# A change to a kernel

A Trainium2 kernel in raw Bass. Each change is traced through the code before it is run; then its result is given, and at the end why.

## The inputs

From the reference program:

~~~python
D_MODEL = 1024
BATCH = 1
SEQ = 2048
DEPTH = 2
CHUNK = 64
EPS = 1e-6
NEG_INF = -1e30
S5_WIDTH = D_MODEL // 2
S5_GROUP = 16
S5_GROUPS = S5_WIDTH // S5_GROUP
S5_STATE = 64
S5_DT_MIN = 1e-3
S5_DT_MAX = 1e-1
SWA_HEAD_DIM = 64
SWA_HEADS = (D_MODEL // 2) // SWA_HEAD_DIM
SWA_KV_HEADS = 2
SWA_GROUP = SWA_HEADS // SWA_KV_HEADS
SWA_WIDTH = SWA_HEADS * SWA_HEAD_DIM
SWA_KV_WIDTH = SWA_KV_HEADS * SWA_HEAD_DIM
SWA_WINDOW = 128
WIN_CHUNKS = SWA_WINDOW // CHUNK
KEY_BLOCK = WIN_CHUNKS * CHUNK
T5_BUCKETS = 32
T5_MAX_DIST = SWA_WINDOW
EVEN_IN = 2 * S5_WIDTH + 2 * SWA_WIDTH + 2 * SWA_KV_WIDTH
EVEN_MIX = S5_WIDTH + SWA_WIDTH
GLA_HEADS = 4
GLA_DK = D_MODEL // 8
GLA_DV = D_MODEL // 4
GLA_K_WIDTH = GLA_HEADS * GLA_DK
GLA_V_WIDTH = GLA_HEADS * GLA_DV
GLA_GATE_RANK = 16
GLA_TAU = 16.0
ODD_IN = 2 * GLA_K_WIDTH + 2 * GLA_V_WIDTH + GLA_GATE_RANK
ODD_MIX = GLA_V_WIDTH
N_EVEN = (DEPTH + 1) // 2
N_ODD = DEPTH // 2
~~~

The reference program's inputs, by name, type and shape:

~~~text
x: float32 [1, 2048, 1024]
norm_w: float32 [2, 1024]
final_norm: float32 [1024]
rel_bias_table: float32 [32, 8]
ev_w_in: float32 [1, 1024, 2304]
ev_w_out: float32 [1, 1024, 1024]
s5_lam_re: float32 [1, 32, 64]
s5_lam_im: float32 [1, 32, 64]
s5_log_dt: float32 [1, 32]
s5_b_re: float32 [1, 32, 64, 16]
s5_b_im: float32 [1, 32, 64, 16]
s5_c_re: float32 [1, 32, 16, 64]
s5_c_im: float32 [1, 32, 16, 64]
s5_d: float32 [1, 512]
s5_w_glu: float32 [1, 512, 512]
s5_b_glu: float32 [1, 512]
swa_sinks: float32 [1, 8]
od_w_in: float32 [1, 1024, 3088]
od_w_out: float32 [1, 1024, 1024]
gla_w_a2: float32 [1, 16, 512]
gla_b_a: float32 [1, 512]
gla_norm: float32 [1, 1024]
~~~

## The kernel

This version passes the check below. Parts that the changes do not touch are left out, as marked.

~~~python
import math
from collections import namedtuple
from contextlib import ExitStack
import numpy as np
import concourse.bass as bass
from concourse import mybir
F32 = mybir.dt.float32
F32R = mybir.dt.float32r
ALU = mybir.AluOpType
ACT = mybir.ActivationFunctionType
AX_X = mybir.AxisListType.X
ds = bass.ds
LN_EXP = "natural_log_exp_and_others"
EXP_TANH = "exp_and_others"
P = 128
SEQ = 2048
D = 1024
KT = D // P
NT = SEQ // P
BLK = 512
# ... lines 21 to 32 left out
CHUNK = 64
# ... lines 34 to 39 left out
NREL = KEYS + CHUNK - 1
# ... lines 41 to 44 left out
RANK = 16
# ... lines 46 to 66 left out
        self.eng, self.sem, self.base, self.n, self.i, self.per = eng, sem, 0, 0, None, 0
# ... lines 68 to 84 left out
class Core:
# ... lines 86 to 98 left out
    def sem(self, name):
        self.allocated.append(self.nc.alloc_semaphore(name=self.tag + name))
        return self.allocated[-1]
# ... lines 102 to 106 left out
        at = lambda name, off, shape, dt=F32: nc.alloc_sbuf_tensor_at("glu_" + name, shape, dt, offset=base + int(off * 1024))
# ... lines 108 to 121 left out
GLU_AT = (2, 3, 0, 1)
GLU_W = 3
# ... lines 124 to 160 left out
def even_layer(nc, c, prm, scr, ht_hi, ht_lo, cst, base, glu, banks):
# ... lines 162 to 194 left out
    at = lambda name, off, shape, dt=F32: nc.alloc_sbuf_tensor_at("ev_" + name, shape, dt, offset=base + int(off * K1))
# ... lines 196 to 202 left out
    eps, half = halfs[:, 0:1], halfs[:, 1:2]
# ... lines 204 to 257 left out
    bank, acc, pair_of_banks = banks[0:5], banks[5:8], banks[8]
# ... lines 259 to 283 left out
    (v_done, v_swapped, z_ready, z_swapped, pz_ready, y_done, squared, arg_ready, tanh_done, g_ready) = (c.sem("s5_" + n) for n in (
        "v_done", "v_swapped", "z_ready", "z_swapped", "pz_ready", "y_done", "squared", "arg_ready", "tanh_done", "g_ready"))
    g_st = c.sems("s5_g_st", 2)
    (set_in, dist_in, dist_ready, dist_sb, dist_out, bias_in, achain, s_done, m_ready, e_done, r_ready, p_ready, p_turned,
     pt_ready, v_turned, v_ready, o_done, o_read) = (c.sem("at_" + n) for n in (
        "set_in", "dist_in", "dist_ready", "dist_sb", "dist_out", "bias_in", "chain", "s_done", "m_ready", "e_done",
        "r_ready", "p_ready", "p_turned", "pt_ready", "v_turned", "v_ready", "o_done", "o_read"))
# ... lines 291 to 295 left out
    def sync(sp):
# ... lines 297 to 393 left out
        def load_bias(pair):
# ... lines 395 to 397 left out
            for kv in range(2):
                h = 4 * kv + 2 * pr + jp
                at_ = h * CHUNK * NREL + CHUNK - 1
                rows = scr["dist"][at_:at_ + CHUNK * (NREL - 1)].rearrange("(q m) -> q m", q=CHUNK)
# ... lines 402 to 421 left out
        def load_gate(b):
            for k in range(4):
                sp.wait_ge(stored[k], 16 * (4 * G_GB // 4 - 4))
            at_ = cols(GLU_AT[b])
# ... lines 426 to 519 left out
    def gpsimd(pool):
# ... lines 521 to 570 left out
        def cos_sin(r):
# ... lines 572 to 581 left out
            split = lambda ap: ap.rearrange("p g (a b) -> p g a b", a=16)
# ... lines 583 to 603 left out
    def scalar(act):
# ... lines 605 to 621 left out
        def split(g):
            act.wait_ge(w_in[min(g, 2)], 16 * max(g - 1, 1))
            if g >= 2:
                act.wait_ge(acc_full, last_of[g - 2] + 1)
            a.copy(w_hi[g % 2][:], raw_of(g)).then_inc(w_hi_done, 1)
# ... lines 627 to 789 left out
    def vector(dve):
# ... lines 791 to 800 left out
        def lower(t):
            for h in range(2):
                dve.wait_ge(hi_done, 2 * t + h + 1)
                sl = (slice(None), slice(4 * h, 4 * h + 4), slice(t * P, (t + 1) * P))
                d.tensor_tensor(ht_lo[sl], x_pt[2 * (t % 2) + h], ht_hi.ap().bitcast(F32)[sl],
                                ALU.subtract).then_inc(lo_done, 1)
# ... lines 807 to 915 left out
        def split(g):
            dve.wait_ge(w_hi_done, g + 1)
            d.tensor_tensor(w_lo[g % 2][:], raw_of(g), w_hi[g % 2].ap().bitcast(F32), ALU.subtract).then_inc(w_ready, 1)
        def silu(n):
            r = silu_of(n)
            dve.wait_ge(th_done, r + 1)
            dve.wait_ge(stored[n % 4], 16 * (n // 4 - 4))
            d.scalar_tensor_tensor(stage[:, n % 4], th[:], 1.0, acc[n % 3], ALU.add, ALU.mult).then_inc(acc_free, 1)
# ... lines 924 to 1219 left out
def gates_output_odd(nc, c, prm, scr, out, ht_hi, ht_lo, ht_hi_at, ht_lo_at, cst, base, glu, bank, carried, first_layer):
    N_Q = 12
    N_IT = 2 * N_Q
    N_SLOT = 4 * N_IT + 2
    R_Q = 8
    GB = 2 * P
    NBLK = SEQ // GB
# ... lines 1227 to 1234 stand in the diff
    N_GATE = GH * NB
    NP = 7
    PRODUCTS = (("A11", "B11"), ("S2", "T2"), ("S3", "T3"), ("A12", "B21"), ("S1", "T1"), ("A22", "T4"), ("S4", "B22"))
# ... lines 1238 to 1241 left out
    S_ORDER = ("S1", "S2", "S4", "S3")
    EV_ORDER = ("U2", "U3", "U4", "C21", "C22", "C12")
    H_AT = {"B11": (0, 0), "T1": (0, 1), "B21": (4, 0), "B22": (4, 1), "T2": (0, 2), "T3": (4, 2), "T4": (0, 3)}
    H_FIRST_HI = ("B11", "B21", "T2", "T3", "T1", "T4", "B22")
    H_FIRST_LO = ("B11", "T3", "T1", "T2", "B21", "T4", "B22")
# ... lines 1247 to 1254 stand in the diff
    WF_HOME = ("B11", "T2", "T3", "B21")
    WF_LOAD_AT = {93: (0, 1), 94: (2, 3)}
    def target(it, role):
        q, half = it % N_Q, it // N_Q
# ... lines 1259 to 1264 left out
    def step(s):
        for half, at_ in enumerate(GLA_AT):
            if at_ <= s < at_ + n_pair // 2:
                return n_pair // 2 * half + s - at_
        return None
    def place(m):
# ... lines 1271 to 1280 stand in the diff
    raw_hi, raw_lo = glu.raw_hi, glu.raw_lo
    g_hi, g_lo, g_raw = glu.g_hi, glu.g_lo, glu.g_raw
# ... lines 1283 to 1292 left out
    eps, half, dec = small[:, 24:25], small[:, 25:26], small[:, 26:30].rearrange("p (a t) -> p a t", a=2)
# ... lines 1294 to 1302 left out
    w_sum = {"S1": at("w_sum1", 72, [P, 4, P])[:], "S4": at("w_sum4", 74, [P, 4, P])[:],
             "S2": at("w_sum2", 66, [P, 4, P])[:], "S3": at("w_sum3", 70, [P, 4, P])[:]}
    w_from = {"A11": w_raw[:, 0, 0:4], "A12": w_raw[:, 0, 4:8], "A21": w_raw[:, 1, 0:4], "A22": w_raw[:, 1, 4:8], **w_sum}
    rows_of = lambda t, o: t[:, H_AT[o][0]:H_AT[o][0] + 4, cols(H_AT[o][1])]
# ... lines 1307 to 1317 stand in the diff
    reset = at("gl_reset", 10, [P, GB])
    cum, e1, e2 = at("gl_cum", 11, [P, GB]), at("gl_exp", 12, [P, GB]), at("gl_exp_neg", 13, [P, GB])
# ... lines 1320 to 1327 left out
    m_on = [at("mf_o0", 52, [P, KT, P]), at("mf_o1", 0, [P, KT, P])]
    m_sil = [at("mf_gate0", 56, [P, KT, P]), at("mf_gate1", 4, [P, KT, P])]
# ... lines 1330 to 1344 left out
    pt = [bank[2].rearrange("p (k t) -> p k t", k=4), bank[3].rearrange("p (k t) -> p k t", k=4)]
    ps_kvatt = bank[2].rearrange("p (k t) -> p k t", k=4)
    ps_kv, ps_att = ps_kvatt[:, 0:3], ps_kvatt[:, 3]
    both = [bank[6 + j].rearrange("p (k t) -> p k t", k=2) for j in range(2)]
# ... lines 1349 to 1362 stand in the diff
        carried[n] for n in ("cum_done", "exp_done", "qk", "s_parts", "kv_done"))
    (att_ready, att_ready_0), (kv_ready, kv_ready_0), (o_done, o_done_0), (st_done, st_done_0), (state_ready, state_ready_0) = (
        carried[n] for n in ("att_ready", "kv_ready", "o_done", "st_done", "state_ready"))
    (ss_done, ss_done_0), (var_done, var_done_0), (rstd_done, rstd_done_0), (on_ready, on_ready_0), (t_done, t_done_0) = (
        carried[n] for n in ("ss_done", "var_done", "rstd_done", "on_ready", "t_done"))
    ot_done, ot_done_0 = carried["ot_done"]
    g_in, ga_in, att_in, gg_done, am_done = glu.g_in, glu.ga_in, glu.att_in, glu.gg_done, glu.am_done
    g_hi_done, g_lo_done, wg_lo_done, half_b = glu.g_hi_done, glu.g_lo_done, glu.w_lo_done, glu.half_b
    (glu_full, g_copied, tanh_glu, mixf_done, mix_hi_done, mix_lo_done, att_hi_done, att_lo_done) = (c.sem("glu_" + n) for n in (
        "full", "g_copied", "tanh", "mixf_done", "mix_hi_done", "mix_lo_done", "att_hi_done", "att_lo_done"))
    (wo_in, wo_in_0), (wf_in, wf_in_0), (mix_in, mix_in_0), (xf_in, xf_in_0), (f_stored, f_stored_0) = (
        carried[n] for n in ("wo_in", "wf_in", "mix_in", "xf_in", "f_stored"))
# ... lines 1375 to 1378 left out
    (o_turned, o_turned_0), (to_hi, to_hi_0), (h_lo_done, h_lo_done_0), (o_full, o_full_0), (x1_done, x1_done_0) = (
        carried[n] for n in ("o_turned", "to_hi", "to_lo", "o_full", "x1_done"))
# ... lines 1381 to 1384 left out
    (wf_hi_done, wf_hi_done_0), (wf_ready, wf_ready_0), (mul_done, mul_done_0), (fn_in, fn_in_0) = (
        carried[n] for n in ("wf_hi_done", "wf_ready", "mul_done", "fn_in"))
# ... lines 1387 to 1392 left out
    product_no = lambda it, w: p_done_0 + NP * it + W_OPS.index(w) + 1
# ... lines 1394 to 1400 stand in the diff
    def sync(sp):
        def load_w(i):
            if i:
                sp.wait_ge(w_ready, w_ready_0 + 1 + w_no(i - 1, "A22"))
                sp.wait_ge(s_added, s_no(i - 1, "S3"))
# ... lines 1406 to 1414 stand in the diff
            k = ROLES.index(role)
            sp.dma_start(target(it, role), out_of[role]).then_inc(stored[k], 16)
# ... lines 1417 to 1434 left out
        def store_sums(k):
            sp.wait_ge(hb_summed, 4 * k + 4)
            kb, t = piece(k)
            sp.dma_start(scr["hb"][4:8, :, kb, t].rearrange("o p t -> p o t"), tb_out[k % 2][:]).then_inc(hb_stored[k % 2], 16)
        def load_h(o):
            it = N_Q - 1
            sp.wait_ge(p_done, product_no(it, W_OPS[H_OPS.index(o)]))
            for j in range(2):
                sp.wait_ge(hb_stored[j], sums_no(N_TB - 2 + j))
            k = H_OPS.index(o)
            sp.dma_start(h_raw[o], scr["hb"][HB.index(o)]).then_inc(h_in[k], 16)
        def load_x4(i):
            h, at_ = place(2 * i)
            ii = at_ // 2
            half, b = divmod(ii // 2, 2)
# ... lines 1450 to 1456 stand in the diff
            gate_no = 8 * half + 4 * b + h
            sp.wait_ge(la_stored[gate_no % 2], la_stored_0[gate_no % 2] + 16 * (gate_no // 2 + 1))
            for role in (("C12", "C22") if b else ("C11", "C21")):
                k = ROLES.index(role)
                sp.wait_ge(stored[k], stored_0[k] + 16 * (N_Q * half + 2 * h + 2))
            sp.dma_start(x4[:, i % 2], scr["heads"][h, 0:5].rearrange("l p t -> p l t")[:, :, ii * GB:(ii + 1) * GB]
                         ).then_inc(x_in[i % 2], 16)
        def store_ot(i):
            h, at_ = place(2 * i)
            ii = at_ // 2
            sp.wait_ge(ot_done, ot_done_0 + (2 * i + 2))
# ... lines 1468 to 1513 left out
        def load_ga(b):
            at_ = cols(GLU_AT[b])
            sp.dma_start(raw_lo[:, 0:4, at_], scr["ga"].rearrange("g p t -> p g t")[:, :, at_]).then_inc(ga_in[b], 16)
        def load_att(b):
            if b == GLU_W:
                sp.wait_ge(glu_full, N_GLU)
            sp.dma_start(raw_lo[:, 4:8, cols(b)], scr["att"].rearrange("g p t -> p g t")[:, :, cols(b)]).then_inc(att_in[b], 16)
            sp.dma_start(raw_hi[:, 4:8, cols(b)], scr["gb"].rearrange("g p t -> p g t")[:, :, cols(b)]).then_inc(att_in[b], 16)
        def load_wo(k):
# ... lines 1523 to 1531 left out
            else:
                for to, at_ in ((0, S5_W + (k - 4) * DH), (DH, S5_W + k * DH)):
                    sp.dma_start(wo_raw[k][to:to + DH], w[at_:at_ + DH, :]).then_inc(wo_in[k], 16)
# ... lines 1535 to 1545 left out
            sp.dma_start(scr["x1"][t * P:(t + 1) * P, :], xo[m % 2][:]).then_inc(x1_stored[m % 2], 16)
        load_g(2)
        load_ga(2)
        load_ga(3)
        load_att(0)
        load_wo(0)
        load_wo(1)
        sp.wait_ge(gg_done, 4)
        sp.wait_ge(g_lo_done, 2)
        load_wo(2)
        load_g(3)
        with nc.allow_non_contiguous_dma(reason="small parameters"):
            sp.dma_start(norm_col, prm["norm_w"][1].rearrange("(k p) -> p k", p=P)).then_inc(mid_in, 16)
            sp.dma_start(ga_b, prm["gla_b_a"][0].rearrange("(h d) -> d h", h=GH)).then_inc(prm_in, 16)
            sp.dma_start(wn, prm["gla_norm"][0].rearrange("(k p) -> p k", p=P)).then_inc(prm_in, 16)
# ... lines 1561 to 1580 left out
        for h in range(GH):
            for at_ in (2 * RANK * h, 2 * RANK * h + RANK):
                sp.dma_start(w2[at_:at_ + RANK], prm["gla_w_a2"][0][:, h * DK:(h + 1) * DK]).then_inc(prm_in, 16)
        for j in range(2):
            sp.wait_ge(x1_stored[j], x1_stored_0[j] + 16 * (NT // 2))
        sp.wait_ge(hn_done, hn_done_0 + NT)
# ... lines 1587 to 1593 stand in the diff
            if j == 0 and 0 < it + 1 < N_IT:
                load_w(it + 1)
# ... lines 1596 to 1610 stand in the diff
            if s >= 3 and even(step(s - 3)):
                store_ot(step(s - 3) // 2)
            for o in H_LOAD_AT.get(s, ()):
# ... lines 1614 to 1628 left out
            if s == 95:
                load_xf(0)
                load_xf(1)
                sp.dma_start(fn, prm["final_norm"].rearrange("(o q n) -> o q n", o=1, q=2).broadcast_to([P, 2, BLK])
                             ).then_inc(fn_in, 16)
        store_out(N_IT - 1, "C21")
        store_out(N_IT - 1, "C12")
        load_mix(2)
        for t in range(NT):
            if t + 3 < NT:
                load_mix(t + 3)
            for q in range(2):
                part = slice(q * BLK, (q + 1) * BLK)
                sp.wait_ge(y_done, y_done_0 + 2 * t + q + 1)
                sp.dma_start(out[t * P:(t + 1) * P, part], xt[t % 2][:, q]).then_inc(f_stored[t % 2], 16)
# ... lines 1644 to 1647 left out
    def gpsimd(pool):
        g = nc.gpsimd
        g.memset(eps, EPS).then_inc(made, 1)
        g.memset(half, -0.5).then_inc(made, 1)
        pool.wait_ge(made, 2)
        def gate_g(b):
            j = GLU_BUF[b]
            pool.wait_ge(g_in[j], 64)
            pool.wait_ge(ga_in[b], 16)
            for k in range(4):
                ga = by_step(raw_lo[:, k, cols(GLU_AT[b])])
                g.tensor_tensor(ga, ga, in_steps(g_raw[j][k // 2][:, k % 2]), ALU.mult).then_inc(gg_done, 1)
# ... lines 1660 to 1663 left out
        def inverse_out(m):
            j = m % 2
            pool.wait_ge(osq_done, osq_done_0 + m + 1)
            g.tensor_tensor(ovar[:, j:j + 1], oss[:, j:j + 1], eps, ALU.add).then_inc(ovar_done, 1)
            pool.wait_ge(ovar_done, ovar_done_0 + m + 1)
            g.tensor_tensor(orstd[:, j:j + 1], ovar[:, j:j + 1], half, ALU.pow).then_inc(orstd_done, 1)
        gate_g(1)
# ... lines 1671 to 1677 stand in the diff
            if m == 3:
# ... lines 1679 to 1681 left out
        def spread(i):
            s = i % 2
            pool.wait_ge(qk, qk_0 + (4 * (i + 1)))
            if i >= 2:
                pool.wait_ge(kv_done, kv_done_0 + (2 * i - 2))
                pool.wait_ge(o_done, o_done_0 + (2 * i - 2))
                pool.wait_ge(state_ready, state_ready_0 + (2 * i - 2))
# ... lines 1689 to 1698 left out
        def weight_sum(i, o):
            prev = i - 1
            if o == "S1":
                pool.wait_ge(w_in[i % 2], 16 * (i // 2 + 1))
                if i:
                    pool.wait_ge(w_ready, w_ready_0 + 1 + w_no(prev, "S1"))
                g.tensor_tensor(w_from["S1"], w_from["A21"], w_from["A22"], ALU.add).then_inc(s_added, 1)
            if o == "S2":
                if i:
                    pool.wait_ge(p_done, product_no(prev, "S2"))
                pool.wait_ge(s_added, s_no(i, "S1"))
                g.tensor_tensor(w_from["S2"], w_from["S1"], w_from["A11"], ALU.subtract).then_inc(s_added, 1)
            if o == "S4":
                if i:
                    pool.wait_ge(w_ready, w_ready_0 + 1 + w_no(prev, "S4"))
                pool.wait_ge(s_added, s_no(i, "S2"))
                g.tensor_tensor(w_from["S4"], w_from["A12"], w_from["S2"], ALU.subtract).then_inc(s_added, 1)
            if o == "S3":
                if i:
                    pool.wait_ge(p_done, product_no(prev, "S3"))
                g.tensor_tensor(w_from["S3"], w_from["A11"], w_from["A21"], ALU.subtract).then_inc(s_added, 1)
        def sums_of_half(k):
# ... lines 1721 to 1725 left out
            g.tensor_tensor(t1, b12, b11, ALU.subtract).then_inc(hb_summed, 1)
            g.tensor_tensor(t3, b22, b12, ALU.subtract).then_inc(hb_summed, 1)
            pool.wait_ge(hb_summed, 4 * k + 1)
# ... lines 1729 to 1740 stand in the diff
                inverse(step(s - 1))
            if even(step(s + 2)):
                spread(step(s + 2) // 2)
            if it + 1 < N_IT:
                for o in {1: ("S1", "S2", "S4"), 2: ("S3",)}.get(j, ()):
# ... lines 1746 to 1754 stand in the diff
            g.tensor_tensor(fvar[:, j:j + 1], fss[:, j:j + 1], eps, ALU.add).then_inc(f_var, 1)
            pool.wait_ge(f_sq, f_sq_0 + 2 * t + 2)
            pool.wait_ge(f_var, f_var_0 + 2 * t + 1)
            g.tensor_tensor(fvar[:, j:j + 1], fvar[:, j:j + 1], fss_b[:, j:j + 1], ALU.add).then_inc(f_var, 1)
            pool.wait_ge(f_var, f_var_0 + 2 * t + 2)
            g.tensor_tensor(frstd[:, j:j + 1], fvar[:, j:j + 1], half, ALU.pow).then_inc(f_rstd, 1)
    def scalar(act):
# ... lines 1762 to 1792 left out
        def upper_wo(k):
            act.wait_ge(wo_in[k], wo_in_0[k] + (16 if k < 4 else 32))
            s.mul(wo_hi[k][:], wo_raw[k][:], out_scale(k)).then_inc(wo_hi_done, 1)
# ... lines 1796 to 1823 left out
        def upper_second(o):
            act.wait_ge(h_in[H_OPS.index(o)], h_in_no(o))
            s.copy(h_hi[o], h_raw[o]).then_inc(h_hi_done, 1)
        def split(i, o):
            if o in S_ORDER:
                act.wait_ge(s_added, s_no(i, o))
            else:
                act.wait_ge(w_in[i % 2], 16 * (i // 2 + 1))
            if i:
                act.wait_ge(p_done, product_no(i - 1, o))
            elif o in spare:
                act.wait_ge(o_full, o_full_0 + NT)
            else:
                act.wait_ge(wo_free, wo_free_0 + 2)
            s.copy(w_hi[o], w_from[o]).then_inc(w_hi_done, 1)
        act.wait_ge(half_b, 1)
        for i in range(N_GLU):
            tanh_of(i)
            if i:
                upper_mix(i - 1)
            if i == 11:
# ... lines 1845 to 1852 stand in the diff
        act.wait_ge(low_in, low_in_0 + 16)
        s.copy(w_low[:, :, 0:RANK], low_raw[:])
# ... lines 1855 to 1870 stand in the diff
        split(0, "S1")
        split(0, "A22")
        s.preload_act_table_set(LN_EXP)
        def gate(k):
            j, h = k % 2, k % GH
            act.wait_ge(z_ps, k + 1)
            if k == N_GATE // 2:
                act.wait_ge(o_done, o_done_0 + n_pair // 2)
            if k >= 2:
                act.wait_ge(la_done, k - 1)
            s.activation(ge[:, j], ps_z[h], ACT.Abs, bias=ga_b[:, h:h + 1]).then_inc(abs_done, 1)
            act.wait_ge(abs_done, k + 1)
            s.activation(ge[:, j], ge[:, j], ACT.Exp, scale=-1.0).then_inc(e_done, 1)
            act.wait_ge(e_done, k + 1)
            s.activation(ge[:, j], ge[:, j], ACT.Ln, bias=1.0).then_inc(l_done, 1)
# ... lines 1886 to 1892 left out
        def copy_kv(m):
# ... lines 1894 to 1896 left out
            if m == 0:
                for j in range(2):
                    act.wait_ge(hb_stored[j], sums_no(N_TB - 2 + j))
            s.copy(kv[:, m % 2], ps_kv).then_inc(kv_ready, 1)
        def square(m):
            j = m % 2
            act.wait_ge(state_ready, state_ready_0 + m + 1)
            if m >= 2:
                act.wait_ge(t_done, t_done_0 + m - 1)
            s.activation(on[:, j], ps_o[j], ACT.Square, scale=DV ** -0.5,
                         accum_out=ss[:, j:j + 1]).then_inc(ss_done, 1)
        def norm(m):
# ... lines 1909 to 1923 stand in the diff
                act.wait_ge(ev_done, ev_no(it - 1, "U4"))
# ... lines 1925 to 1927 left out
            s.copy(u_sum[:], acc_of(it)["C11"]).then_inc(u_copied, 1)
        def take_c11(it):
            act.wait_ge(p_done, product_no(it, "A12"))
            if it:
# ... lines 1932 to 1937 stand in the diff
                act.wait_ge(f_full, f_full_0 + 2 * t - 2)
            if t == 0:
                act.wait_ge(p_done, product_no(N_IT - 1, "S2"))
            s.copy(m_hi[t % 2][:], m_on[t % 2][:]).then_inc(m_hi_done, 1)
        act.wait_ge(prm_in, 176)
        for s_ in range(N_SLOT):
            it, j = divmod(s_, 4)
            if s_ and step(s_ - 1) is not None:
# ... lines 1946 to 1964 stand in the diff
                    split(it, o)
                if j and it + 1 < N_IT:
                    split(it + 1, o)
            if j == 0 and it < N_IT:
                copy_first(it)
            if s_ == 0:
# ... lines 1971 to 1996 stand in the diff
            if t + 2 < NT:
                split_mix(t + 2)
    def vector(dve):
        v = nc.vector
        def split(i, o):
            dve.wait_ge(w_hi_done, w_hi_done_0 + w_no(i, o))
            if o == "S2":
                dve.wait_ge(s_added, s_no(i, "S4"))
            v.tensor_tensor(w_lo[o], w_from[o], w_hi[o].bitcast(F32), ALU.subtract).then_inc(w_ready, 1)
# ... lines 2006 to 2021 left out
        def lower_first(o):
            dve.wait_ge(h_hi_done, H_FIRST_HI.index(o) + 1)
            v.tensor_tensor(h_lo[o], h_raw[o], h_hi[o].bitcast(F32), ALU.subtract).then_inc(h_lo_done, 1)
        def lower_second(o):
            dve.wait_ge(h_hi_done, NP + H_SECOND.index(o) + 1)
            v.tensor_tensor(h_lo[o], h_raw[o], h_hi[o].bitcast(F32), ALU.subtract).then_inc(h_lo_done, 1)
# ... lines 2028 to 2032 left out
        def combine(it, o):
            acc = acc_of(it)
            role = {"U3": "C22", "U4": "C12"}.get(o, o)
# ... lines 2036 to 2039 left out
            if o in ("U3", "U4"):
                dve.wait_ge(p_done, product_no(it, "S3" if o == "U3" else "S1"))
                dve.wait_ge(ev_done, ev_no(it, "U2"))
                ops = (out_of[role], acc["U3" if o == "U3" else "C22"], u_sum[:])
            if o == "C21":
                dve.wait_ge(p_done, product_no(it, "A22"))
                dve.wait_ge(ev_done, ev_no(it, "U3"))
                ops = (out_of["C21"], acc["C21"], out_of["C22"])
            if o == "C22":
                dve.wait_ge(ev_done, ev_no(it, "C21"))
                ops = (out_of["C22"], acc["C22"], out_of["C22"])
            if o == "C12":
                dve.wait_ge(p_done, product_no(it, "S4"))
                dve.wait_ge(ev_done, ev_no(it, "U4"))
                ops = (out_of["C12"], acc["C12"], out_of["C12"])
            if o in ("U3", "U4", "C21") and it:
# ... lines 2056 to 2064 stand in the diff
            if k == N_GATE // 2:
                dve.wait_ge(o_done, o_done_0 + n_pair // 2)
            if k >= 2:
                dve.wait_ge(la_stored[j], la_stored_0[j] + 16 * (k // 2))
            v.tensor_scalar(gm[:, j], ps_z[h], ga_b[:, h:h + 1], 0.0, ALU.add, ALU.min).then_inc(m_done, 1)
        def gate_log(k):
            j = k % 2
            dve.wait_ge(l_done, k + 1)
            dve.wait_ge(m_done, k + 1)
            v.tensor_tensor(gm[:, j], gm[:, j], ge[:, j], ALU.subtract).then_inc(la_done, 1)
        def cumulate(i):
# ... lines 2076 to 2080 left out
                dve.wait_ge(exp_done, exp_done_0 + (2 * i))
            v.tensor_tensor_scan(cum[:], reset[:], x4[:, i % 2, 2], 0.0, ALU.mult, ALU.add).then_inc(cum_done, 1)
# ... lines 2083 to 2088 stand in the diff
                dve.wait_ge(s_parts, s_parts_0 + (4 * (i - 1)))
            v.scalar_tensor_tensor(qg[:, s], x4[:, s, 0], DK ** -0.5, e1[:], ALU.mult, ALU.mult).then_inc(qk, 1)
# ... lines 2091 to 2131 left out
        def lower_mix(i):
            b, q = divmod(i, 4)
            dve.wait_ge(mix_hi_done, i + 1)
            at_ = cols(GLU_AT[b])
# ... lines 2136 to 2142 left out
        def lower_wo(k):
            dve.wait_ge(wo_hi_done, wo_hi_done_0 + k + 1)
            v.scalar_tensor_tensor(wo_lo[k][:], wo_raw[k][:], out_scale(k), wo_hi[k].ap().bitcast(F32), ALU.mult,
                                   ALU.subtract).then_inc(wo_lo_done, 1)
        def residual(m):
# ... lines 2148 to 2150 left out
            for q in range(2):
                half_row = slice(q * BLK, (q + 1) * BLK)
                v.tensor_tensor(xo[j][:, half_row], out_acc[2 * j + q], xo[j][:, half_row], ALU.add).then_inc(x1_done, 1)
# ... lines 2154 to 2157 left out
        for i in range(N_GLU):
            mixed(i)
            if i:
                lower_mix(i - 1)
            for k in ((0,), (1, 2), (3,), ())[i % 4] if i < 12 else ():
# ... lines 2163 to 2170 stand in the diff
        dve.wait_ge(low_hi_done, low_hi_done_0 + 1)
        for r in range(2):
# ... lines 2173 to 2175 left out
        for m in range(NT - 1):
# ... lines 2177 to 2180 left out
            if m == 11:
                sum_first("T3")
                sum_first("T1")
                sum_first("T2")
            for o in {12: ("B11", "T3"), 13: ("T1",)}.get(m, ()):
                lower_first(o)
# ... lines 2187 to 2198 stand in the diff
        v.memset(reset[:], 1.0).then_inc(made, 1)
        dve.wait_ge(made, 3)
        v.memset(reset[:].rearrange("p (c t) -> p c t", t=CHUNK)[:, :, 0:1], 0.0).then_inc(made, 1)
# ... lines 2202 to 2208 stand in the diff
            v.tensor_tensor(m_lo[j][:], m_on[j][:], m_hi[j].ap().bitcast(F32), ALU.subtract).then_inc(m_lo_done, 1)
        dve.wait_ge(prm_in, 176)
        for s in range(N_SLOT):
# ... lines 2212 to 2214 left out
            if it < N_IT:
                for o in {1: ("U2",), 2: ("U3",), 3: ("U4", "C21", "C22")}.get(j, ()):
                    combine(it, o)
            for half in range(2):
# ... lines 2219 to 2261 stand in the diff
        gated(1)
        lower(1)
        dve.wait_ge(fn_in, fn_in_0 + 16)
        for t in range(NT):
            j = t % 2
            dve.wait_ge(xf_in[j], xf_in_0[j] + 16 * (t // 2 + 1))
            for q in range(2):
                dve.wait_ge(f_full, f_full_0 + 2 * t + q + 1)
                v.tensor_tensor(xt[j][:, q], facc[2 * j + q], xt[j][:, q], ALU.add).then_inc(x_done, 1)
# ... lines 2271 to 2277 left out
    def tensor(pe):
        ident = cst["ident"]
        def product(it, q):
            w, h = PRODUCTS[q]
# ... lines 2282 to 2291 stand in the diff
                pe.wait_ge(ev_done, ev_no(it - 1, ("U3", "C22", "C21", None, "C12")[q]))
            if q == 3:
                pe.wait_ge(u_copied, it + 1)
            if q == 5:
                pe.wait_ge(ev_done, ev_no(it, "U2"))
            if q == 6:
                pe.wait_ge(c11_done, it + 1)
# ... lines 2299 to 2304 left out
        def low_part(half, b, o, first_, last_):
            pe.wait_ge(h_lo_done, h_lo_no(half, o))
# ... lines 2307 to 2319 left out
        def gate_products(i):
# ... lines 2321 to 2329 left out
            at_ = GLU_W * BLK + q * P
# ... lines 2331 to 2338 left out
        def out_products(m):
            j = m % 2
            t = slice(m * P, (m + 1) * P)
            if m % 4 == 0:
                pe.wait_ge(mix_lo_done, 4 * GLU_AT.index(m // 4) + 4)
                pe.wait_ge(att_lo_done, m // 4 + 1)
            if m == 0:
                pe.wait_ge(g_lo_done, 2 + 12)
            if m == 1:
                pe.wait_ge(mix_lo_done, N_GLU)
            if m >= 2:
                pe.wait_ge(x1_done, x1_done_0 + 2 * m - 2)
            for k in range(KT):
                if m == 0:
                    pe.wait_ge(wo_lo_done, wo_lo_done_0 + k + 1)
                for r, (x, w) in enumerate(((ht_hi, wo_hi), (ht_lo, wo_hi), (ht_hi, wo_lo))):
                    for q in range(2):
                        mm = pe.matmul(out_acc[2 * j + q], x[:, k, t], w[k][:, q * BLK:(q + 1) * BLK],
                                       start=(k == 0 and r == 0), stop=(k == KT - 1 and r == 2))
# ... lines 2358 to 2370 left out
        def gates(b):
# ... lines 2372 to 2383 left out
            for h in range(GH):
                rows = slice(2 * RANK * h, 2 * RANK * (h + 1))
# ... lines 2386 to 2480 left out
def hybrid_trunk(nc, prm, out):
# ... lines 2482 to 2494 left out
    with ExitStack() as ctx:
# ... lines 2496 to 2504 left out
        pair_of_banks = ctx.enter_context(nc.psum_tensor("score_banks", [P, 2, BLK], F32))
# ... lines 2506 to 2553 left out
~~~

## The check

Each version is built for the chip and then run in the instruction-level simulator with its race detector on. The run must end, and the outputs must be finite and agree with the reference within bounds. A version can fail by a data race, a semaphore race, a deadlock, NaN or inf, wrong values, a read of memory that it has not written, or a refusal by the build. The simulator fills memory that was never written with NaN and refuses most reads of bytes that still belong to an earlier tile. The race detector takes semaphore waits and drains, with what follows from them, as order. Queue order serves between TensorE's matmuls and transposes, except in the row-tile case below; on another engine it does not order a compute instruction's write after an earlier compute instruction's read, whatever the distance. It also counts as data races, when nothing orders them, two engines on one PSUM bank and 32-partition quadrant, reads included; two matmuls from different row tiles of one tiling mode into one bank and quadrant; and two Pool instructions in which different Q7 cores both read or both write the same 16 partitions, the cores being counted from each operand's start partition. A wait on an engine's compute instruction covers its earlier compute instructions. Most reads of SBUF or PSUM bytes last written under another tensor's name are refused, padding included.

## Change 1, to the kernel above

~~~diff
--- before.py
+++ after.py
@@ -1227,8 +1227,8 @@
     PAIRS = NT
     HALF = PAIRS // 2
     n_pair = GH * PAIRS
-    GLA_AT = (17, 64)
-    GATE_AT = (4, 51)
+    GLA_AT = (13, 59)
+    GATE_AT = (3, 51)
     LOW_AT = ((1, 2), (50, 50))
     N_TB = 8
     TB_AT = 3
@@ -1247,8 +1247,6 @@
     H_LOAD_AT = {45: ("B11", "T2"), 46: ("T3", "B21"), 47: ("T4", "T1"), 48: ("B22",)}
     H_SPLIT_AT = {46: ("B11",), 47: ("T2", "T3"), 48: ("B21", "T4"), 49: ("T1",), 50: ("B22",)}
     H_SECOND = ("B11", "T2", "T3", "B21", "T4", "T1", "B22")
-    H_LO_POOL = ("T3", "T4")
-    H_LO_DVE = ("B11", "T2", "B21", "T1", "B22")
     HB = ("B11", "B12", "B21", "B22", "T1", "T2", "T3", "T4")
     ROLES = ("C11", "C22", "C21", "C12")
     FINAL_BANKS = (0, 1, 4, 5)
@@ -1271,10 +1269,8 @@
         half, r = divmod(m, n_pair // 2)
         return r // HALF, HALF * half + r % HALF
     def gates_at(s):
-        return [8 * half + s - at_ for half, at_ in enumerate(GATE_AT) if 0 <= s - at_ < 8]
+        return [8 * half + 2 * (s - at_) + n for half, at_ in enumerate(GATE_AT) if 0 <= s - at_ < 4 for n in range(2)]
     even = lambda m: m is not None and m % 2 == 0
-    is_r = lambda it: 0 <= it < N_IT and it % N_Q >= R_Q
-    sil_no = lambda it, role: 4 * ((it // N_Q) * (N_Q - R_Q) + it % N_Q - R_Q) + ROLES.index(role)
     N_GLU = 4 * NB
     K1 = 1024
     at = lambda name, off, shape, dt=F32: nc.alloc_sbuf_tensor_at("odd_" + name, shape, dt, offset=base + int(off * K1))
@@ -1307,11 +1303,10 @@
     h_hi, h_lo = ({o: rows_of(t, o) for o in H_AT} for t in (ht_hi, ht_lo))
     h_raw = {o: rows_of(raw_lo, o) for o in H_AT}
     turned_at = (raw_hi[:, 0:4, cols(1)], raw_hi[:, 4:8, cols(1)])
-    tb_in = [at(f"hb_in{j}", (20, 4)[j], [P, 4, BLK // 2]) for j in range(2)]
+    tb_in = [at(f"hb_in{j}", (20, 6)[j], [P, 4, BLK // 2]) for j in range(2)]
     tb_out = [at(f"hb_out{j}", 24 + 4 * j, [P, 4, BLK // 2]) for j in range(2)]
     stage = at("stage", 34, [P, 4, BLK])
     out_of = {r: stage[:, k] for k, r in enumerate(ROLES)}
-    tanh = at("gate_tanh", 42, [P, BLK])
     u_sum = at("u_sum", 48.5, [P, BLK])
     fn = raw_lo[:, 0:2, cols(3)]
     x4 = at("gl_in", 0, [P, 2, 5, GB])
@@ -1349,14 +1344,15 @@
     ps_o, ps_s = [t[:, 0] for t in both], [t[:, 1] for t in both]
     ps_t = bank[3][:, 0:2 * P].rearrange("p (k t) -> p k t", k=2)
     ps_z = [bank[b] for b in (2, 3, 6, 7)]
+    m_th = [(bank[2], bank[3]), (bank[6], bank[7])]
     facc = [bank[b] for b in FINAL_BANKS]
     w_in = c.sems("w_in", 2)
-    (u_copied, c11_done, s_added, h_hi_done, hb_summed, h_lo_pool, low_full, low_free) = (c.sem(n) for n in (
-        "u_copied", "c11_done", "s_added", "h_hi_done", "hb_summed", "h_lo_pool", "low_full", "low_free"))
+    (u_copied, c11_done, s_added, h_hi_done, hb_summed, low_full, low_free) = (c.sem(n) for n in (
+        "u_copied", "c11_done", "s_added", "h_hi_done", "hb_summed", "low_full", "low_free"))
     (h_in, h_in_0), (hb_stored, hb_stored_0), (h_summed, h_summed_0) = (
         carried[n] for n in ("h_in", "hb_stored", "h_summed"))
-    (prm_in, made, z_ps, abs_done, e_done, l_done, m_done, la_done, tanh_done, sil_done) = (c.sem(n) for n in (
-        "prm_in", "made", "z_ps", "abs_done", "e_done", "l_done", "m_done", "la_done", "tanh_done", "sil_done"))
+    (prm_in, made, z_ps, abs_done, e_done, l_done, m_done, la_done, tanh_done, half_done) = (c.sem(n) for n in (
+        "prm_in", "made", "z_ps", "abs_done", "e_done", "l_done", "m_done", "la_done", "tanh_done", "half_done"))
     (w_hi_done, w_hi_done_0), (w_ready, w_ready_0), (p_done, p_done_0), (ev_done, ev_done_0), (x_in, x_in_0) = (
         carried[n] for n in ("w_hi_done", "w_ready", "acc_full", "acc_free", "x_in"))
     (cum_done, cum_done_0), (exp_done, exp_done_0), (qk, qk_0), (s_parts, s_parts_0), (kv_done, kv_done_0) = (
@@ -1394,7 +1390,7 @@
     ev_no = lambda it, o: ev_done_0 + len(EV_ORDER) * it + EV_ORDER.index(o) + 1
     w_no = lambda it, w: NP * it + W_ORDER.index(w) + 1
     s_no = lambda it, w: 4 * it + S_ORDER.index(w) + 1
-    h_lo_no = lambda half, o: h_lo_done_0 + (NP + H_LO_DVE.index(o) if half else H_FIRST_LO.index(o)) + 1
+    h_lo_no = lambda half, o: h_lo_done_0 + (NP + H_SECOND.index(o) if half else H_FIRST_LO.index(o)) + 1
     h_in_no = lambda o: h_in_0[H_OPS.index(o)] + 16 * (N_TB // 2 if H_OPS.index(o) < 2 else 0) + 16
     turned_no = lambda j: hb_stored_0[j] + 32 * 4
     sums_no = lambda k: turned_no(k % 2) + 16 * (k // 2 + 1)
@@ -1406,9 +1402,7 @@
             q = i % N_Q
             sp.dma_start(w_raw[:], prm["od_w_in"][2 * q:2 * q + 2].rearrange("g p k n -> p g k n")).then_inc(w_in[i % 2], 16)
         def store_out(it, role):
-            if is_r(it):
-                sp.wait_ge(sil_done, sil_no(it, role) + 1)
-            elif role == "C11":
+            if role == "C11":
                 sp.wait_ge(c11_done, it + 1)
             else:
                 sp.wait_ge(ev_done, ev_no(it, role))
@@ -1450,7 +1444,7 @@
             if i >= 2:
                 sp.wait_ge(kv_done, kv_done_0 + (2 * i - 2))
                 sp.wait_ge(qk, qk_0 + (4 * (i - 1)))
-            if i == 0:
+            if i == 1:
                 sp.wait_ge(hb_summed, 4 * N_TB)
             if i % (n_pair // 4) == 0:
                 sp.wait_ge(z_ps, 8 * half + 8)
@@ -1587,7 +1581,7 @@
         sp.dma_start(causal[:], prm["causal"]).then_inc(prm_in, 16)
         for s in range(N_SLOT):
             it, j = divmod(s, 4)
-            for k in gates_at(s - 2):
+            for k in gates_at(s - 1):
                 b, h = divmod(k, GH)
                 sp.wait_ge(la_done, k + 1)
                 sp.dma_start(scr["heads"][h, 2][:, b * BLK:(b + 1) * BLK], gm[:, k % 2]).then_inc(la_stored[k % 2], 16)
@@ -1596,15 +1590,12 @@
             if s == 0:
                 store_turned(NT - 1)
             before = it - 1
-            if j == 3 and it < N_IT and not is_r(it):
+            if j == 3 and it < N_IT:
                 store_out(it, "C11")
             if j == 0 and before >= 0:
-                for role in (("C11",) if is_r(before) else ("C21", "C22")):
-                    store_out(before, role)
+                store_out(before, "C21")
+                store_out(before, "C22")
             if j == 1 and before >= 0:
-                store_out(before, "C22" if is_r(before) else "C12")
-            if j == 2 and is_r(before) and s < N_SLOT:
-                store_out(before, "C21")
                 store_out(before, "C12")
             if even(step(s + 4)):
                 load_x4(step(s + 4) // 2)
@@ -1671,7 +1662,7 @@
         gate_g(2)
         gate_att(0)
         gate_g(3)
-        for m in range(NT):
+        for m in range(NT - 1):
             inverse_out(m)
             if m == 0:
                 gate_att(1)
@@ -1729,12 +1720,12 @@
             g.tensor_tensor(t2, b22, t1, ALU.subtract).then_inc(hb_summed, 1)
             pool.wait_ge(hb_summed, 4 * k + 3)
             g.tensor_tensor(t4, b21, t2, ALU.subtract).then_inc(hb_summed, 1)
-        def lower_second(o):
-            pool.wait_ge(h_hi_done, NP + H_SECOND.index(o) + 1)
-            g.tensor_tensor(h_lo[o], h_raw[o], h_hi[o].bitcast(F32), ALU.subtract).then_inc(h_lo_pool, 1)
         pool.wait_ge(wo_free, wo_free_0 + 2)
-        for o in S_ORDER:
-            weight_sum(0, o)
+        weight_sum(0, "S1")
+        weight_sum(0, "S2")
+        inverse_out(NT - 1)
+        weight_sum(0, "S4")
+        weight_sum(0, "S3")
         for s in range(N_SLOT):
             it, j = divmod(s, 4)
             if s and step(s - 1) is not None:
@@ -1746,9 +1737,6 @@
                     weight_sum(it + 1, o)
             if 0 <= s - TB_AT < N_TB:
                 sums_of_half(s - TB_AT)
-            for o in H_SPLIT_AT.get(s, ()):
-                if o in H_LO_POOL:
-                    lower_second(o)
         for t in range(NT):
             j = t % 2
             pool.wait_ge(f_sq, f_sq_0 + 2 * t + 1)
@@ -1845,8 +1833,8 @@
                 upper_att(0)
             for k in ((0,), (1, 2), (3,), ())[i % 4] if i < 12 else ():
                 split_g(1 + i // 4, k)
-            if i in (5, 7, 9, 11, 13):
-                upper_wo((i - 5) // 2)
+            if i in (6, 8, 10, 12, 14):
+                upper_wo((i - 6) // 2)
         upper_mix(N_GLU - 1)
         for k in range(5, KT):
             upper_wo(k)
@@ -1855,16 +1843,17 @@
         s.copy(w_low[:, :, 2 * RANK:3 * RANK], low_raw[:]).then_inc(low_hi_done, 1)
         act.wait_ge(mid_in, mid_in_0 + 16)
         for m in range(NT):
+            if m == NT - 1:
+                split(0, "A11")
             if m:
                 upper_out(m - 1)
             if m == NT - 1:
-                split(0, "A11")
+                split(0, "S2")
             square_out(m)
             if m in (1, 4, 7):
                 upper_att((m + 2) // 3)
             for o in {9: ("B11",), 10: ("B21",), 12: ("T2", "T3"), 13: ("T1",)}.get(m, ()):
                 upper_first(o)
-        split(0, "S2")
         upper_first("T4")
         split(0, "A12")
         split(0, "S3")
@@ -1909,15 +1898,6 @@
             j = m % 2
             act.wait_ge(rstd_done, rstd_done_0 + m + 1)
             s.activation(on[:, j], ps_o[j], ACT.Copy, scale=rstd[:, j:j + 1]).then_inc(on_ready, 1)
-        def silu_tanh(it, role):
-            r = sil_no(it, role)
-            if role == "C11":
-                act.wait_ge(c11_done, it + 1)
-            else:
-                act.wait_ge(ev_done, ev_no(it, role))
-            if r >= 1:
-                act.wait_ge(sil_done, r)
-            s.activation(tanh[:], out_of[role], ACT.Tanh, scale=0.5).then_inc(tanh_done, 1)
         def copy_first(it):
             act.wait_ge(p_done, product_no(it, "A11"))
             if it:
@@ -1932,6 +1912,16 @@
                 k = ROLES.index("C11")
                 act.wait_ge(stored[k], stored_0[k] + 16 * it)
             s.copy(out_of["C11"], acc_of(it)["C11"]).then_inc(c11_done, 1)
+        def mix_tanh(t):
+            j = t % 2
+            act.wait_ge(mix_in[j], mix_in_0[j] + 32 * (t // 2 + 1))
+            if t < 2:
+                act.wait_ge(ot_done, ot_done_0 + n_pair)
+            else:
+                act.wait_ge(mul_done, mul_done_0 + t - 1)
+            for h in range(2):
+                s.activation(m_th[j][h].rearrange("p (k t) -> p k t", k=4), m_sil[j][:, 4 * h:4 * h + 4], ACT.Tanh, scale=0.5
+                             ).then_inc(tanh_done, 1)
         def split_mix(t):
             act.wait_ge(mul_done, mul_done_0 + t + 1)
             if t >= 2:
@@ -1946,19 +1936,13 @@
                 square(step(s_ - 1))
             if j == 2 and it < N_IT:
                 take_c11(it)
-            if j == 0 and is_r(it - 1):
-                silu_tanh(it - 1, "C22")
-            if j == 1 and is_r(it - 1):
-                silu_tanh(it - 1, "C21")
             if even(step(s_ + 2)):
                 exps(step(s_ + 2) // 2)
             if s_ and step(s_ - 1) is not None:
                 norm(step(s_ - 1))
             if step(s_ + 1) is not None:
                 copy_kv(step(s_ + 1))
-            if s_ == GATE_AT[1] + 8:
-                s.preload_act_table_set(EXP_TANH)
-            if s_ == GATE_AT[0] + 8:
+            if s_ in (GATE_AT[0] + 4, GATE_AT[1] + 4):
                 s.preload_act_table_set(EXP_TANH)
             for o in W_SPLIT_AT[j]:
                 if j == 0 and it < N_IT:
@@ -1971,26 +1955,28 @@
                 upper_out(NT - 1)
             if s_ == 1:
                 upper_first("B22")
-            if j == 1 and is_r(it - 1):
-                silu_tanh(it - 1, "C12")
-            if j == 3 and is_r(it):
-                silu_tanh(it, "C11")
             for o in H_SPLIT_AT.get(s_, ()):
                 upper_second(o)
             if s_ == GATE_AT[1]:
                 s.preload_act_table_set(LN_EXP)
             for k in gates_at(s_):
                 gate(k)
+            if s_ == 93:
+                mix_tanh(0)
+            if s_ == 94:
+                split_mix(0)
             for k in {94: (0, 1), 95: (2, 3, 4), 96: (5, 6, 7)}.get(s_, ()):
-                if k == 4:
-                    split_mix(0)
                 act.wait_ge(wf_in[k], wf_in_0[k] + 16)
                 s.activation(wf_hi[k], wf_raw[k], ACT.Copy, scale=wn[:, k:k + 1]).then_inc(wf_hi_done, 1)
+            if s_ == 96:
+                mix_tanh(1)
         split_mix(1)
         for q in range(4):
             act.wait_ge(stored[q], stored_0[q] + 16 * N_IT)
         for t in range(NT):
             j = t % 2
+            if t + 2 < NT:
+                mix_tanh(t + 2)
             for q, total in enumerate((fss, fss_b)):
                 act.wait_ge(x_done, x_done_0 + 2 * t + q + 1)
                 s.activation(junk[:, q], xt[j][:, q], ACT.Square, scale=D ** -0.5, accum_out=total[:, j:j + 1]).then_inc(f_sq, 1)
@@ -2056,9 +2042,6 @@
                 k = ROLES.index(role)
                 dve.wait_ge(stored[k], stored_0[k] + 16 * it)
             v.tensor_tensor(*ops, ALU.add).then_inc(ev_done, 1)
-        def silu(it, role):
-            dve.wait_ge(tanh_done, sil_no(it, role) + 1)
-            v.scalar_tensor_tensor(out_of[role], tanh[:], 1.0, out_of[role], ALU.add, ALU.mult).then_inc(sil_done, 1)
         def gate_min(k):
             j, h = k % 2, k % GH
             dve.wait_ge(abs_done, k + 1)
@@ -2083,6 +2066,8 @@
         def prepare(i):
             s = i % 2
             dve.wait_ge(exp_done, exp_done_0 + (2 * i + 2))
+            if i == 0:
+                dve.wait_ge(hb_summed, 4 * N_TB)
             if i >= 2:
                 dve.wait_ge(kv_done, kv_done_0 + (2 * i - 2))
                 dve.wait_ge(o_done, o_done_0 + (2 * i - 2))
@@ -2163,8 +2148,8 @@
                 lower_g(1 + i // 4, k)
             if i == 12:
                 lower_att(0)
-            if i in (6, 8, 10, 12, 14):
-                lower_wo((i - 6) // 2)
+            if i in (7, 9, 11, 13, 15):
+                lower_wo((i - 7) // 2)
         lower_mix(N_GLU - 1)
         for k in range(5, KT):
             lower_wo(k)
@@ -2187,12 +2172,12 @@
         split(0, "A11")
         residual(NT - 1)
         sum_first("T4")
+        split(0, "S2")
         lower_first("T2")
         normed_out(NT - 1)
-        split(0, "S2")
-        lower_first("B21")
         split(0, "A12")
         split(0, "S3")
+        lower_first("B21")
         lower_first("T4")
         split(0, "S1")
         split(0, "A22")
@@ -2202,7 +2187,14 @@
         def gated(t):
             j = t % 2
             dve.wait_ge(mix_in[j], mix_in_0[j] + 32 * (t // 2 + 1))
-            v.scalar_tensor_tensor(m_on[j][:], m_on[j][:], 0.5, m_sil[j][:], ALU.mult, ALU.mult).then_inc(mul_done, 1)
+            halved = v.scalar_tensor_tensor(m_on[j][:], m_on[j][:], 0.5, m_sil[j][:], ALU.mult, ALU.mult)
+            halved.then_inc(half_done, 1)
+            dve.wait_ge(half_done, t + 1)
+            for h in range(2):
+                dve.wait_ge(tanh_done, 2 * t + h + 1)
+                rows = m_on[j][:, 4 * h:4 * h + 4]
+                part = v.scalar_tensor_tensor(rows, m_th[j][h].rearrange("p (k t) -> p k t", k=4), 1.0, rows, ALU.add, ALU.mult)
+            part.then_inc(mul_done, 1)
         def lower(t):
             j = t % 2
             dve.wait_ge(m_hi_done, m_hi_done_0 + t + 1)
@@ -2219,43 +2211,34 @@
                 for k in range(2):
                     if s == LOW_AT[half][k] + 1:
                         take_low(half, k)
+            for k in gates_at(s - 1):
+                gate_log(k)
             if s and step(s - 1) is not None:
                 advance(step(s - 1))
             if s > 1 and step(s - 2) is not None:
                 take(step(s - 2))
             if even(step(s + 2)):
                 prepare(step(s + 2) // 2)
-            if j == 0 and is_r(it - 1):
-                silu(it - 1, "C22")
-            if j == 1 and is_r(it - 1):
-                silu(it - 1, "C21")
             if even(step(s + 3)):
                 cumulate(step(s + 3) // 2)
             if step(s + 1) is not None:
                 mask(step(s + 1))
-            for k in gates_at(s - 1):
-                gate_log(k)
             for o in W_SPLIT_AT[j]:
                 if j == 0 and it < N_IT:
                     split(it, o)
                 if j and it + 1 < N_IT:
                     split(it + 1, o)
-            if j == 1 and is_r(it - 1):
-                silu(it - 1, "C12")
-            if j == 3 and is_r(it):
-                silu(it, "C11")
             if s == 1:
                 lower_first("B22")
             for o in H_SPLIT_AT.get(s, ()):
-                if o in H_LO_DVE:
-                    lower_second(o)
+                lower_second(o)
             for k in gates_at(s):
                 gate_min(k)
+            if s == 93:
+                gated(0)
             if s == 94:
-                gated(0)
+                lower(0)
             for k in {94: (0, 1), 95: (2, 3, 4), 96: (5, 6, 7)}.get(s, ()):
-                if k == 4:
-                    lower(0)
                 dve.wait_ge(wf_hi_done, wf_hi_done_0 + k + 1)
                 v.scalar_tensor_tensor(wf_lo[k], wf_raw[k], wn[:, k:k + 1], wf_hi[k].bitcast(F32),
                                        ALU.mult, ALU.subtract).then_inc(wf_ready, 1)
@@ -2282,10 +2265,7 @@
             out_ = ("C11", "U2", "U3", "C11", "C22", "C21", "C12")[q]
             pe.wait_ge(w_ready, w_ready_0 + 1 + w_no(it, w))
             if it % N_Q == 0:
-                if it and h in H_LO_POOL:
-                    pe.wait_ge(h_lo_pool, H_LO_POOL.index(h) + 1)
-                else:
-                    pe.wait_ge(h_lo_done, h_lo_no(it // N_Q, h))
+                pe.wait_ge(h_lo_done, h_lo_no(it // N_Q, h))
             if it == 0 and q in (2, 4):
                 pe.wait_ge(x1_done, x1_done_0 + 2 * NT - 2)
             if it and q in (0, 1, 2, 4):
~~~

### Trace

1. Hunks in order:
- `GLA_AT` (17, 64) to (13, 59); `GATE_AT` (4, 51) to (3, 51).
- `H_LO_POOL`, `H_LO_DVE` removed; `lower_second` moves wholly to DVE.
- `gates_at` gives two gates a slot over four slots; `is_r`, `sil_no` removed.
- `tb_in[1]` offset 4 to 6 KiB; the `tanh` buffer removed.
- `m_th` added on PSUM banks 2, 3, 6, 7; `half_done` added; `h_lo_pool`, `sil_done` dropped; `h_lo_no` renumbered.
- SP: `store_out` waits, the `hb_summed` wait of `load_x4` moved from i = 0 to i = 1, gate-log stores one slot earlier, store slots made uniform.
- Pool: `inverse_out(NT - 1)` moved between the weight sums; `lower_second` removed.
- ScalarE: `upper_wo` slots, prologue splits, `silu_tanh` removed, `mix_tanh` added, table preloads moved.
- DVE: `silu` removed, `prepare(0)` waits `hb_summed`, prologue order, `gated` rewritten, `gate_log` earlier.
- PE: `product` waits only `h_lo_done`.

2. `GLA_AT`. `n_pair` = 4 × 16 = 64, so `step(s)` is 0..31 for s = 13..44 and 32..63 for s = 59..90. Gates run at slots 3..6 (k = 0..7) and 51..54 (k = 8..15). The consumers are taken below.

3. `gates_at` with two gates a slot: does `gm` or `ge` form a cycle? gate(2) at slot 4 waits `la_done` 1; DVE gives it in slot 4 through `gate_log(0)`, placed before `gate_min(2)`. `gate_min(2)` waits `la_stored[0]` 16, and SP stores k = 0 in slot 4 after `la_done` 1. k = 8 is stored at slot 52. No gate waits on work queued behind itself.

4. `tb_in[1]` covers 6..10 KiB. `x4` is 2 × 5 × 256 × 4 = 10240 bytes, its slot 0 being 0..5 KiB and slot 1 being 5..10. load_x4(0) therefore misses `tb_in[1]`, and load_x4(1) waits `hb_summed` 32, by which the sums have read it. That closes the moved wait for these bytes. `prepare(0)` runs at slot 11 and waits the same count; Pool's sums are at slots 3..10, so it can be met.

5. H lowering. DVE now increments `h_lo_done` in `H_SPLIT_AT` order: B11, T2, T3, B21, T4, T1, B22. `H_SECOND` has that order, and `h_lo_no` counts `NP + H_SECOND.index(o) + 1`. The numbers agree.

6. SP slots. After the change, for every iteration `it`: C11 at slot 4·it + 3, C21 and C22 at slot 4·it + 4, C12 at slot 4·it + 5. Within a slot these stand before `if even(step(s + 4)): load_x4(step(s + 4) // 2)`. `load_x4` waits for role in `(("C12", "C22") if b else ("C11", "C21"))`: `stored_0[k] + 16 * (N_Q * half + 2 * h + 2)`. Is every such store issued by SP before the load that waits for it?

7. First half, first trip: step(13) = 0, so load_x4(0) is issued at slot 9. place(0) gives h = 0, at_ = 0, half = 0, b = 0; the wait is C11 and C21 at 16 × 2, iterations 0 and 1. C21 of iteration 1 is issued at slot 8. This trip closes with one slot to spare. A middle trip: h = 1 begins at m = 8, s = 21, load at slot 17; it needs iterations 0..3, whose C21 goes out at slot 16. h = 3, m = 24: load at 33, needing iteration 7, whose C21 goes out at slot 32. Those hold as well.

8. Second half, first trip: step(59) = 32, which is even, so load_x4(16) is issued at s = 55. place(32): half = 1, r = 0, h = 0, at_ = 8. Then ii = 4, and divmod(ii // 2, 2) = divmod(2, 2) = (1, 0), so half = 1, b = 0. The wait is C11 and C21 at 16 × (12 + 0 + 2) = 16 × 14, so iterations 0..13 must be stored.

9. At s = 55, it = 13 and j = 3, so C11 of iteration 13 has just been issued: 14 C11 stores. For C21, `if j == 0 and before >= 0: store_out(before, "C21")` issues iteration 12 at s = 52 and iteration 13 only at s = 56. At s = 55 only 13 C21 stores exist, so `stored[2]` reaches at most `stored_0 + 208`, while SP waits for `stored_0 + 224`.

10. Could anything else raise that semaphore? The printed increment is in `store_out`, called only from SP's own body. `take_c11` waits `stored_0 + 16 * it` and `combine` waits `16 * it`, which fit one store per role per iteration. The missing increment comes from a DMA that SP issues after the wait it is stuck in, in its one in-order instruction stream. With `GLA_AT[1]` = 64 the load stood at slot 60, after the store at 56; five slots earlier puts it before. SP blocks for ever; `x_in` for load_x4(16) never arrives, and ScalarE and DVE stop once later outputs need `stored`.

11. Tail of SP. The loop now runs C21 and C22 of iteration 23 at s = 96 and C12 at s = 97, yet the lines after the loop `store_out(N_IT - 1, "C21")` and `store_out(N_IT - 1, "C12")` stay, with no hunk on them. Each role is thus stored twice to one DRAM target, with no printed wait on `stored` between. The Trainium skill's DMA engine page says two DMAs through the same queue are not ordered, so this would be a write-write race, or a muddled count of 25 × 16 on `stored`. It lies behind the stop at s = 55 and cannot be reached.

12. `mix_tanh` and `gated`. ScalarE writes fp32 PSUM banks 2, 3 or 6, 7 after `ot_done` of all 64 pairs, or after `mul_done` t - 1, which covers gated(t - 2)'s reads. `gated` waits `half_done` before rereading `m_on`, and `tanh_done` 2t + h + 1 before each half; each DVE instruction has at most one PSUM tensor input, which the Trainium skill's PSUM page allows. The value is on · 0.5 · g · (1 + tanh(g/2)), the same SiLU. Nothing fails here.

13. Prologue. Pool's `inverse_out(15)` comes after the S1 and S2 sums; ScalarE's `split(0, "S2")` needs `s_added` 2, which Pool gives before that `inverse_out`. `W_ORDER` is left out, so the split numbering is not judged.

14. Weighing: the self-wait of SP at slot 55 rests on printed numbers alone and happens on every schedule. The doubled final stores come some forty slots later. The forecast is a deadlock, SP waiting at load_x4(16) for its own later C21 store.

Verdict before the run: it deadlocks (chance of passing: 3 in 100).

### Result

The version deadlocked.

~~~text
DeadlockException: Deadlock detected!
simulate(): machine quiescent with 5 timeline(s) still parked — deadlock:
  Core 0: SP waits for an instruction of its own.
  Core 0: SP is stuck at I-1814 (DMACopy, kernel.py:1456): ev_stored2 (Sem138) is 432 and must be >= 448. SP I-1819 (DMACopy, kernel.py:1410) would add 16, but comes 3 instructions after this wait, on the same engine; 11 more instructions would add to it.
  Core 0: PL is stuck at I-3059 (EventSemaphore, just before kernel.py:1680): ev_at_r_ready (Sem216) is 96 and must be >= 100. DVE I-10097 (TensorScalarPtr, kernel.py:2075) would add 1, but comes 8 instructions after I-10085, where DVE is stuck; 63 more instructions would add to it.
  Core 0: PE is stuck at I-17608 (EventSemaphore, just before kernel.py:2377): ev_at_r_ready (Sem216) is 96 and must be >= 100. DVE I-10097 (TensorScalarPtr, kernel.py:2075) would add 1, but comes 8 instructions after I-10085, where DVE is stuck; 63 more instructions would add to it.
  Core 0: ACT is stuck at I-6241 (EventSemaphore, just before kernel.py:1880): ev_at_s_done (Sem213) is 48 and must be >= 49. DVE I-10087 (TensorScalarPtr, kernel.py:2065) would add 1, but comes 2 instructions after I-10085, where DVE is stuck; 15 more instructions would add to it.
  Core 0: DVE is stuck at I-10085 (EventSemaphore, just before kernel.py:2065): ev_at_in0 (Sem224) is 896 and must be >= 912. SP I-1814 (DMACopy, kernel.py:1456) would add 16, but SP is stuck at it; 7 more instructions would add to it.
~~~

## Trying a fix

Step 9 found it: `ev_stored2` at 432 is 224 + 208, the wanted 448 is 224 + 224, and I-1819, `store_out`'s line 1410, follows the stuck line 1456. `GLA_AT[1]` must be 60. Step 11's doubled final stores need deleting too.

~~~diff
--- before.py
+++ after.py
@@ -1228,5 +1228,5 @@
     HALF = PAIRS // 2
     n_pair = GH * PAIRS
-    GLA_AT = (13, 59)
+    GLA_AT = (13, 60)
     GATE_AT = (3, 51)
     LOW_AT = ((1, 2), (50, 50))
@@ -1623,6 +1623,4 @@
                 sp.dma_start(fn, prm["final_norm"].rearrange("(o q n) -> o q n", o=1, q=2).broadcast_to([P, 2, BLK])
                              ).then_inc(fn_in, 16)
-        store_out(N_IT - 1, "C21")
-        store_out(N_IT - 1, "C12")
         load_mix(2)
         for t in range(NT):
~~~

Second-half loads for head h start at slot 56 + 8h, where SP has just issued the C21 store they need; C12 is earlier still. At 60, `take(63)` falls in DVE slot 93, ahead of `gated(0)`, so `mix_tanh(0)` can get its `ot_done`; 61 would block there. Each role is stored 24 times. The remaining risk is the left-out placing of `load_mix` and any race in the tail that the deadlock hid. Chance of passing: 72 in 100.

The patched version passed the check.

The run confirms that both hunks together pass (not run on a chip); neither was tested alone. The patch cures the fault and gives up one slot of the earlier second half. For "`GLA_AT[1]` must be 60", the printed lines show only that it must be at least 60. That 60 lets `mix_tanh(0)` get its `ot_done` and that "61 would block there" rest on the line that increments `ot_done`, which is left out; 61 was not run. "C12 is earlier still" holds only relative to the load: C12 goes out at slot 57 + 8h, one slot after C21, and the first load that waits for it stands at slot 60 + 8h.

## Why change 1 failed

The deciding rule comes from the code and the Trainium skill's DMA engine page: the issuing sequencer performs a DMA's semaphore wait before dispatch, so a store that stands later in SP's own stream can never meet it. Before the change, the later `GLA_AT` left four slots between that store and the load. A chip would hang too (not run).

The trace in hindsight. The forecast was right, and by the real cause, in steps 8 and 9.

Step 10 has one false detail: "ScalarE and DVE stop once later outputs need `stored`". DVE is parked on `ev_at_in0`, 896 of 912, which I-1814 would raise; ACT waits on `ev_at_s_done` for DVE's I-10087.

Step 11's doubled stores are supported: I-1819 plus 11 more is 12 additions, while iterations 13 to 23 give 11. The patched version deletes both lines. Whether they would race was not run.

Step 13 left the split numbering open because `W_ORDER` is not printed. The patched version, which leaves those splits as they were, passed.

To carry over. An instruction that must satisfy a wait of its own engine has to stand before that wait in the engine's instruction stream. When a slot constant moves loads earlier in an unrolled schedule, recount every load against the stores of its own engine that it waits on.
